# A change to a kernel

A Trainium2 kernel in Tile. Each change is traced through the code before it is run; then its result is given, and at the end why.

## The inputs

From the reference program:

~~~python
D_MODEL = 1024
BATCH = 1
SEQ = 256
DEPTH = 1
F32 = jnp.float32
MEM_LEN = 256
DIFF_HEADS = 8
DIFF_HEAD_DIM = 64
DIFF_V_DIM = 2 * DIFF_HEAD_DIM
ROPE_THETA = 500000.0
ROT_DIM = DIFF_HEAD_DIM // 4
Q_BLOCK = 128
GDN_HEADS = 8
GDN_HEAD_DIM = 128
CONV_WIDTH = 4
CHUNK = 64
MEM_HEADS = 4
MEM_HEAD_DIM = D_MODEL // MEM_HEADS
N_EXPERTS = 32
TOP_K = 4
EXPERT_FF = D_MODEL
SWIGLU_LIMIT = 7.0
SWIGLU_ALPHA = 1.702
EXPERT_BLOCK = 128
DEEPNORM_ALPHA = (2 * DEPTH) ** 0.25
DEEPNORM_BETA = (8 * DEPTH) ** -0.25
DIFF_QK_W = DIFF_HEADS * 2 * DIFF_HEAD_DIM
DIFF_V_W = DIFF_HEADS * DIFF_V_DIM
GDN_W = GDN_HEADS * GDN_HEAD_DIM
IN_SPLITS = (DIFF_QK_W, DIFF_QK_W, DIFF_V_W, GDN_W, GDN_W, GDN_W, GDN_W,
             GDN_HEADS, GDN_HEADS, D_MODEL, D_MODEL)
IN_PROJ_W = 3 * DIFF_QK_W + 4 * GDN_W + 2 * GDN_HEADS + 2 * D_MODEL
kernel_name = "hybrid_diffattn_gdn_moe_deepnorm"
~~~

The reference program's inputs, by name, type and shape:

~~~text
x: float32 [1, 256, 1024]
mem: float32 [1, 256, 1024]
positions: int32 [1, 256]
w_in: float32 [1, 1024, 9232]
diff_lambda_q1: float32 [1, 64]
diff_lambda_k1: float32 [1, 64]
diff_lambda_q2: float32 [1, 64]
diff_lambda_k2: float32 [1, 64]
diff_subln_g: float32 [1, 128]
w_diff_o: float32 [1, 1024, 1024]
gdn_conv_w: float32 [1, 4, 3072]
gdn_A_log: float32 [1, 8]
gdn_dt_bias: float32 [1, 8]
gdn_norm_g: float32 [1, 128]
w_gdn_o: float32 [1, 1024, 1024]
w_mix_o: float32 [1, 1024, 1024]
ln1_g: float32 [1, 1024]
ln1_b: float32 [1, 1024]
w_cq: float32 [1, 1024, 1024]
w_ck: float32 [1, 1024, 1024]
w_cv: float32 [1, 1024, 1024]
w_co: float32 [1, 1024, 1024]
ln2_g: float32 [1, 1024]
ln2_b: float32 [1, 1024]
w_router: float32 [1, 1024, 32]
b_router: float32 [1, 32]
w_exp_in: float32 [1, 32, 1024, 2048]
b_exp_in: float32 [1, 32, 2048]
w_exp_out: float32 [1, 32, 1024, 1024]
b_exp_out: float32 [1, 32, 1024]
ln3_g: float32 [1, 1024]
ln3_b: float32 [1, 1024]
~~~

## The kernel

This version passes the check below. Parts that the changes do not touch are left out, as marked.

~~~python
import math
from contextlib import ExitStack
import numpy as np
import concourse.bacc as bacc
import concourse.bass as bass
import concourse.tile as tile
from concourse import mybir
from concourse.bass_utils import run_bass_kernel_spmd
from concourse.masks import make_identity
from concourse._compat import with_exitstack
F32 = mybir.dt.float32
F32R = mybir.dt.float32r
BF16 = mybir.dt.bfloat16
I32 = mybir.dt.int32
U32 = mybir.dt.uint32
AF = mybir.ActivationFunctionType
OP = mybir.AluOpType
AX = mybir.AxisListType
P = 128
D = 1024
T = 256
NT = T // P
KT = D // P
E = 32
CAP = 64
HD = 8
NB = (2, 3, 3)
NRING = (3, 3, 3)
NG = 2
ND = 4
DP = 8
ALPHA = 2.0 ** 0.25
LAMBDA_INIT = 0.8 - 0.6 * math.exp(0.0)
NEG = -1.0e30
BIG = 3.0e38
ROPE_THETA = 500000.0
ROT = 16
DQ, DK, DV, GQ, GK, GV, GZ, GB, GA, GTA, GTB = (
    0, 1024, 2048, 3072, 4096, 5120, 6144, 7168, 7176, 7184, 8208)
@with_exitstack
def layer_kernel(ctx, tc, a, out, dbg=None):
    nc = tc.nc
    dbg = dbg or {}
    def probe(name, src):
        if name in dbg:
            nc.sync.dma_start(dbg[name], src)
    PSUM = bass.MemoryType.PSUM
    left, right = ExitStack(), ExitStack()
    def pool(stack, name, bufs=1, side="left"):
        return stack.enter_context(tc.tile_pool(name=name, bufs=bufs, side=side, reuse_waits="tile"))
    stP = ExitStack()
    pg = stP.enter_context(tc.tile_pool(name="pg", bufs=NB[0], space=PSUM))
    pj = stP.enter_context(tc.tile_pool(name="pj", bufs=NB[1], space=PSUM))
    pp = stP.enter_context(tc.tile_pool(name="pp", bufs=NB[2], space=PSUM))
    keep = pool(ctx, "keep")
    ring = pool(ctx, "ring", bufs=NRING[0])
    def gbank(name):
        return pg.tile([P, 512], F32, tag="pg", name=name)
    def jbank(name):
        return pj.tile([P, 512], F32, tag="pj", name=name)
    def bank(name):
        return pp.tile([P, 512], F32, tag="pp", name=name)
    def v4(ps):
        return ps.rearrange("p (u c) -> p u c", u=4)
    def v2(ps, n=2):
        return ps.rearrange("p (u c) -> p u c", u=2)
# ... lines 67 to 75 left out
    def wchunk(view, name, parts=1):
        w = ring.tile([P, 8, 512], F32, tag="ring", name=name)
        n = 512 // parts
        for c in range(0, 512, n):
            nc.sync.dma_start(w[:, :, c:c + n], view[:, :, c:c + n])
        return w
    def sq(name, half):
        return a[name][0].rearrange("(k p) n -> p k n", p=P)[:, :, half * 512:half * 512 + 512]
    def split_load(dst, src, name):
        h, l = dst
        raw = ring.tile([P, KT, T], F32, tag="ring", name=name + "raw")
        for q in range(2):
            ks = slice(4 * q, 4 * q + 4)
            nc.sync.dma_start(raw[:, ks], src[:, ks])
            if q == 0 and name == "xT":
                nc.sync.dma_start(feat, a["feat"])
        for q in range(2):
            ks = slice(4 * q, 4 * q + 4)
# ... lines 94 to 96 left out
    def hl_tile(p, tag, name):
        t = p.tile([P, 2, 8, T], F32R, tag=tag, name=name)
        return t[:, 0], t[:, 1]
    feat = wk.tile([P, 8 * 16 + 96 + 2], F32, name="feat")
# ... lines 101 to 103 left out
    rows = tp.tile([P, 16 + 256], F32, tag="u", name="rows")
    alog, dtb = rows[:, 0:8], rows[:, 8:16]
    lamv = rows[:, 16:272].rearrange("p (i d) -> p i d", i=4)
    posi = wk.tile([P, NT], I32, name="posi")
    xT = hl_tile(A0, "xT", "xT")
    xraw = split_load(xT, a["xT"], "xT")
    ws0 = [wchunk(w_in[0], "w_g00", 2)]
    nc.sync.dma_start(rows, a["rows"].to_broadcast([P, 16 + 256]))
    nc.sync.dma_start(posi, a["positions"].rearrange("o (t p) -> p (o t)", p=P))
    upper = wk.tile([P, P], F32, name="upper")
    nc.sync.dma_start(upper, a["masks"][:, 0:P])
    msk = mk.tile([P, 3 * P + 7 * 32], F32, name="msk")
    nc.sync.dma_start(msk, a["masks"][:, P:])
    ident = keep.tile([P, P], F32, name="ident")
    make_identity(nc, ident)
    iota_s = keep.tile([P, T], F32, name="iota_s")
    nc.gpsimd.iota(iota_s, pattern=[[1, T]], base=0, channel_multiplier=0,
                   allow_small_or_imprecise_dtypes=True)
    Gt = keep.tile([P, NT, E], F32, name="Gt")
    posm = keep.tile([P, NT, E], F32, name="posm")
    cnt_i = keep.tile([1, E], I32, name="cnt_i")
    ones = wk.tile([P, P], F32, name="ones")
    nc.gpsimd.memset(ones, 1.0)
    def rsqrt(p, v, n, tag, steps=3):
        h = p.tile([P, n], I32, tag=tag + "h", name=tag + "h")
        nc.vector.tensor_scalar(h, v.bitcast(I32), 1, None, op0=OP.arith_shift_right)
        s = p.tile([P, n], I32, tag=tag + "s", name=tag + "s")
        nc.vector.tensor_scalar(s, h, -1.0, float(0x5F3759DF), op0=OP.mult, op1=OP.add)
        y = s.bitcast(F32)
        t = p.tile([P, n], F32, tag=tag + "t", name=tag + "t")
        r = p.tile([P, n], F32, tag=tag + "r", name=tag + "r")
# ... lines 135 to 143 left out
    abT = tp.tile([16, T], F32, tag="th", name="abT")
# ... lines 145 to 148 left out
    ab = wk.tile([P, NT, 16], F32, name="ab")
    nc.vector.tensor_copy(ab, ps_ab2[:, 0:32].rearrange("p (t n) -> p t n", t=NT))
    nc.vector.tensor_scalar(convw, convw, 0.5, None, op0=OP.mult)
    def split(raw, shape, name):
        h = hl.tile(shape, F32R, tag="wh", name=name + "h")
        l = hl.tile(shape, F32R, tag="wl", name=name + "l")
        nc.scalar.activation(h, raw, AF.Copy)
        nc.vector.tensor_tensor(l, raw, h, op=OP.subtract)
        return h, l
    def proj_fm(ps, src, w, cb, name):
        h, l = split(w[:, :, cb * P:(cb + 1) * P], [P, KT, P], f"{name}{cb}")
        for k in range(KT):
            nc.tensor.matmul(ps, h[:, k, :], src[0][:, k, :], start=k == 0, stop=False)
            nc.tensor.matmul(ps, h[:, k, :], src[1][:, k, :], start=False, stop=False)
            nc.tensor.matmul(ps, l[:, k, :], src[0][:, k, :], start=False, stop=k == KT - 1)
# ... lines 164 to 177 left out
    def fm_chunk(src, view, name, half, done):
        w = wchunk(view, f"w_{name}{half}")
        def part(pr):
            ps = jbank(f"ps_{name}{half}{pr}")
            for j in range(2):
                proj_fm(ps[:, j * T:(j + 1) * T], src, w, pr * 2 + j, f"w{name}{half}")
            j0 = half * 4 + pr * 2
            done(slice(j0, j0 + 2), v2(ps))
        return [lambda: part(0), lambda: part(1)]
    def fm_pairs(src, view, name, done):
        for half in range(2):
            for part in fm_chunk(src, view(half), name, half, done):
                part()
    def gate_chunk(c):
        i, half = c // 2, c % 2
        return fm_chunk(xT, w_in[14 + c], f"gt{i}", half, lambda js, ps: nc.scalar.activation(
            gates[i][:, js, :], ps, AF.Tanh, scale=0.5))
    goT = hl_tile(A0, "goT", "goT")
    gates = [A0.tile([P, 8, T], F32, tag=f"gate{i}", name=f"gate{i}") for i in range(2)]
# ... lines 197 to 199 left out
    def split_evac(dst, hs, ts, ps, scale, name):
        h, l = dst[0][:, hs, ts], dst[1][:, hs, ts]
        nc.scalar.activation(h, ps, AF.Copy, scale=scale)
        nc.vector.scalar_tensor_tensor(l, ps, scale, h, op0=OP.mult, op1=OP.subtract)
    B32 = [slice(32 * b, 32 * b + 32) for b in range(4)]
    def cmask(i):
        return msk[:, None, 3 * P + 32 * i:3 * P + 32 * i + 32].to_broadcast([P, 4, 32])
    def c4(ps):
        return ps[:, 0:128].rearrange("p (u c) -> p u c", u=4)
    def turn(dst, src):
        nc.vector.transpose(dst.rearrange("p u c -> p (u c)"), src.rearrange("p u c -> p (u c)"))
    def diag(ps, l, r):
        for u in range(4):
            for b in range(4):
                nc.tensor.matmul(ps[B32[b], u * 32:u * 32 + 32], l[B32[b], u, :], r[B32[b], u, :],
                                 start=True, stop=True, tile_position=(32 * b, 32 * b))
    units = [(hl_, c) for hl_ in range(2) for c in range(2)]
    marks = []
    def gdn_proj(g, extra=()):
        res = []
        ws = [ws0.pop() if ws0 else wchunk(w_in[2 * g], f"w_g{g}0"), wchunk(w_in[2 * g + 1], f"w_g{g}1")]
        for i in range(3):
            dst = gp.tile([P, 2, T], F32, tag="qkv"[i] + "T", bufs=2, name=f"{'qkv'[i]}T{g}")
            u = tp.tile([P, 2, T], F32, tag="u", name=f"u{g}{i}")
# ... lines 224 to 235 left out
            th = tp.tile([P, 2, T], F32, tag="th", name=f"th{g}{i}")
# ... lines 237 to 241 left out
        zs = gp.tile([P, NT, 2 * P], F32, tag="zs", bufs=2, name=f"zs{g}")
# ... lines 243 to 248 left out
    def gdn_chain(g, QT, KTt, VT, zs):
        H = [2 * g, 2 * g + 1]
        Hs = slice(2 * g, 2 * g + 2)
        ps_n = gbank(f"ps_n{g}")
        for i, src in enumerate((QT, KTt)):
            s2 = tp.tile([P, 2, T], F32, tag="th", name=f"s2_{i}{g}")
# ... lines 255 to 260 left out
        ss = gp.tile([P, 2, NT, 2], F32, tag="ss", name=f"ss{g}")
# ... lines 262 to 265 left out
        bk = gp.tile([P, NT, 2], F32, tag="bk", name=f"bk{g}")
        nc.vector.tensor_tensor(bk, beta[:, :, Hs], rk, op=OP.mult)
        bk2 = gp.tile([P, NT, 2], F32, tag="bk2", name=f"bk2{g}")
        nc.vector.tensor_tensor(bk2, bk, rk, op=OP.mult)
        nbkg = gp.tile([P, 2], F32, tag="nbkg", name=f"nbkg{g}")
        nc.vector.scalar_tensor_tensor(nbkg, bk2[:, 1, :], -1.0, eG[:, 1, Hs], op0=OP.mult, op1=OP.mult)
        psT = gbank(f"psT{g}")
        for u, (hh, c) in enumerate(units):
            gcol = gdec[:, c, H[hh]:H[hh] + 1]
            sl = psT[:, u * P:(u + 1) * P]
            nc.tensor.matmul(sl, gcol.to_broadcast([P, P]), upper, start=True, stop=False)
            nc.tensor.matmul(sl, identb, m_decT, start=False, stop=True)
        qkT = gp.tile([P, 4, P], F32, tag="qkT", name=f"qkT{g}")
# ... lines 279 to 282 left out
        for u, (hh, c) in enumerate(units):
            gcol = gdec[:, c, H[hh]:H[hh] + 1]
            sl = psD[:, u * P:(u + 1) * P]
            nc.tensor.matmul(sl, gcol.to_broadcast([P, P]), upper, start=True, stop=False)
            nc.tensor.matmul(sl, identb, m_dec, start=False, stop=True)
        L = gp.tile([P, 4, P], F32, tag="L", name=f"L{g}")
# ... lines 289 to 298 left out
        Lc, Rc, Tc = (gp.tile([P, 4, 32], F32, tag=n, name=f"{n}{g}") for n in ("Lc", "Rc", "Tc"))
        for b in range(4):
            if b % 2:
                nc.vector.tensor_copy(Lc[B32[b]], L[B32[b], :, B32[b]])
            else:
                nc.scalar.activation(Lc[B32[b]], L[B32[b], :, B32[b]], AF.Copy)
        turn(Rc, Lc)
# ... lines 306 to 309 left out
        R = gp.tile([P, 4, P], F32, tag="R", name=f"R{g}")
# ... lines 311 to 314 left out
        kx = gp.tile([P, 4, P], F32, tag="kx", name=f"kx{g}")
        for u, (hh, c) in enumerate(units):
            s = eGl[:, 0, H[hh]:H[hh] + 1] if c == 0 else nbkg[:, hh:hh + 1]
            nc.scalar.activation(kx[:, u, :], ps_k[:, u * P:(u + 1) * P], AF.Copy, scale=s)
        ps_v = gbank(f"ps_v{g}")
        for u, (hh, c) in enumerate(units):
            nc.tensor.transpose(ps_v[:, u * P:(u + 1) * P], VT[:, hh, c * P:(c + 1) * P], ident)
        vb = gp.tile([P, 4, P], F32, tag="vb", name=f"vb{g}")
# ... lines 323 to 330 left out
        for n in range(4):
            p1 = gbank(f"p1_{g}_{n}")
            diag(p1, Lc, Rc)
            W = gp.tile([P, 4, 32], F32, tag="W", name=f"W{g}_{n}")
# ... lines 335 to 346 left out
        W = gp.tile([P, 4, 32], F32, tag="W", name=f"W{g}_4")
# ... lines 348 to 361 left out
        T6 = gp.tile([P, 4, 64], F32, tag="T6", name=f"T6{g}")[0:64]
# ... lines 363 to 365 left out
        W6 = gp.tile([P, 4, 64], F32, tag="W6", name=f"W6{g}")[0:64]
# ... lines 367 to 371 left out
        go = gp.tile([P, NT, 2, P], F32, tag="go", name=f"go{g}")
# ... lines 373 to 378 left out
        vw = gp.tile([P, 4, P], F32, tag="vw", name=f"vw{g}")
# ... lines 380 to 386 left out
        S = gp.tile([P, 2, P], F32, tag="T6", name=f"S{g}")
# ... lines 388 to 397 left out
        v1 = gp.tile([P, 2, P], F32, tag="W6", name=f"v1{g}")
# ... lines 399 to 407 left out
        gss = gp.tile([P, NT, 2], F32, tag="gss", name=f"gss{g}")
        for c in range(NT):
            for hh in range(2):
                j = tp.tile([P, P], F32, tag="same", bufs=1, name=f"gj{g}{c}{hh}")
                nc.scalar.activation(j, go[:, c, hh, :], AF.Square, accum_out=gss[:, c, hh:hh + 1])
        rq2 = gp.tile([P, NT, 2], F32, tag="rq2", name=f"rq2{g}")
# ... lines 414 to 417 left out
        gsc = gp.tile([P, NT, 2], F32, tag="gsc", name=f"gsc{g}")
# ... lines 419 to 428 left out
    def diff_v(g2):
        w = wchunk(w_in[12 + g2], f"w_dv{g2}")
        dv = dp.tile([P, NT, 512], F32, tag="dv", bufs=1, name=f"dv{g2}")
        pss = proj_tm(xT, w, 0, 512, f"dv{g2}")
        for t in range(NT):
            nc.scalar.activation(dv[:, t], pss[t], AF.Copy)
        return dv
    def diff_qk(g):
        w = wchunk(w_in[8 + g], f"w_d{g}")
        dT = dp.tile([P, 4, T], F32, tag="dT", bufs=1, name=f"dT{g}")
        pss = proj_tm(xT, w, 0, 512, f"d{g}")
        for t in range(NT):
            nm = f"d{g}{t}"
            tok = dp.tile([P, 512], F32, tag="tok", name="tok" + nm)
            nc.scalar.activation(tok, pss[t], AF.Copy)
            v = tok.rearrange("p (g d) -> p g d", d=64)
            t1, t2 = v[:, :, 0:8], v[:, :, 8:16]
            cb = cos[:, t, None, :].to_broadcast([P, 8, 8])
            sb = sin[:, t, None, :].to_broadcast([P, 8, 8])
            r4 = dp.tile([P, 4, 8, 8], F32, tag="r4", bufs=1, name="r4" + nm)
            nc.vector.tensor_tensor(r4[:, 0], t1, cb, op=OP.mult)
# ... lines 450 to 461 left out
    def diff_attn(g, dT, dv):
        do = dp.tile([P, NT, 2, P], F32, tag="do", bufs=1, name=f"do{g}")
        dss = dp.tile([P, NT, 2], F32, tag="dss", bufs=1, name=f"dss{g}")
        for hh in range(2):
            h = 2 * g + hh
            ex = dp.tile([P, 2, 2, T], F32, tag="ex", name=f"ex{h}")
            mx = dp.tile([P, 2, 2], F32, tag="mx", name=f"mx{h}")
            se = dp.tile([P, 2, 2], F32, tag="se", name=f"se{h}")
            for c in range(2):
                ps = bank(f"ps_s{h}{c}")
                rows = slice(c * 64, c * 64 + 64)
                q, k = dT[rows, hh], dT[rows, 2 + hh]
                nc.tensor.matmul(ps[:, 0:P], q[:, 0:P], k[:, 0:P], start=True, stop=False)
                nc.tensor.matmul(ps[:, 0:P], identb, m_causal, start=False, stop=True)
# ... lines 476 to 494 left out
            pT = dp.tile([P, 3, P], F32, tag="pT", name=f"pT{h}")
# ... lines 496 to 501 left out
            for t in range(NT):
                j = tp.tile([P, P], F32, tag="same", bufs=1, name=f"dj{h}{t}")
# ... lines 504 to 514 left out
    with tc.issue_after(marks[1].ins), tc.issue_after(marks[0].ins):
        beta = wk.tile([P, NT, HD], F32, name="beta")
        gdec = wk.tile([P, NT, HD], F32, name="gdec")
# ... lines 518 to 520 left out
        spx = wk.tile([P, NT, HD], F32, name="spx")
        spa = wk.tile([P, NT, HD], F32, name="spa")
        spu = wk.tile([P, NT, HD], F32, name="spu")
        nc.vector.tensor_tensor(spx, ab[:, :, 8:16], dtb[:, None, :].to_broadcast([P, NT, HD]), op=OP.add)
        nc.vector.tensor_scalar(spa, spx, -1.0, None, op0=OP.mult)
        nc.vector.tensor_tensor(spa, spa, spx, op=OP.min)
# ... lines 527 to 534 left out
        nc.vector.scalar_tensor_tensor(gdec, spx, 0.0, gdec, op0=OP.max, op1=OP.add)
        nc.vector.scalar_tensor_tensor(gdec, gdec, -1.0, alog[:, None, :].to_broadcast([P, NT, HD]),
                                       op0=OP.mult, op1=OP.mult)
        ps_c = gbank("ps_c")
# ... lines 539 to 541 left out
        Gc = wk.tile([P, NT, HD], F32, name="Gc")
        Gn = wk.tile([P, NT, HD], F32, name="Gn")
        eG = wk.tile([P, NT, HD], F32, name="eG")
        eGl = wk.tile([P, NT, HD], F32, name="eGl")
# ... lines 546 to 551 left out
        identb = wk.tile([P, P], BF16, name="identb")
        nc.scalar.activation(identb, ident, AF.Copy)
        addm = wk.tile([P, 3, P], BF16, name="addm")
# ... lines 555 to 557 left out
        lprod = tp.tile([P, 2, 64], F32, tag="th", name="lprod")
        nc.vector.tensor_tensor(lprod[:, 0, :], lamv[:, 0, :], lamv[:, 1, :], op=OP.mult)
        nc.vector.tensor_tensor(lprod[:, 1, :], lamv[:, 2, :], lamv[:, 3, :], op=OP.mult)
        lsum = wk.tile([P, 2], F32, name="lsum")
        nc.vector.tensor_reduce(lsum, lprod, axis=AX.X, op=OP.add)
        nc.scalar.activation(lsum, lsum, AF.Exp)
        nlam = wk.tile([P, 1], F32, name="nlam")
# ... lines 565 to 567 left out
        posf = wk.tile([P, NT], F32, name="posf")
        nc.vector.tensor_copy(posf, posi)
        invf = np.power(np.float32(ROPE_THETA), -np.arange(0, ROT, 2, dtype=np.float32) / np.float32(ROT))
        ang = wk.tile([P, NT, 8], F32, name="ang")
        for i in range(8):
            nc.vector.tensor_scalar(ang[:, :, i], posf, float(invf[i]), None, op0=OP.mult)
        rr = wk.tile([P, NT, 8], F32, name="rr")
        rn = wk.tile([P, NT, 8], F32, name="rn")
        MAGIC = 12582912.0
        TWO_PI = 2.0 * math.pi
# ... lines 578 to 588 left out
        PI_LO = 3.1415925
        nc.vector.tensor_scalar(rr, rr, PI_LO, -PI_LO, op0=OP.min, op1=OP.max)
        nc.vector.tensor_scalar(rn, rn, PI_LO, -PI_LO, op0=OP.min, op1=OP.max)
        sin = wk.tile([P, NT, 8], F32, name="sin")
        cos = wk.tile([P, NT, 8], F32, name="cos")
# ... lines 594 to 596 left out
    for g in range(4):
# ... lines 598 to 602 left out
        if g < 3:
            cur = gdn_proj(g + 1, gate_chunk(g) if g < NG else ())
    for c in range(NG, 4):
        for part in gate_chunk(c):
# ... lines 607 to 614 left out
    def load_ln(name, p, tag):
        gb = p.tile([P, 2, D], F32, tag=tag, bufs=1, name=name + "_gb")
        nc.gpsimd.dma_start(gb[:, 0], a[name + "_g"].to_broadcast([P, D]))
        nc.gpsimd.dma_start(gb[:, 1], a[name + "_b"].to_broadcast([P, D]))
        return gb
    memT = hl_tile(mp_, "memT", "memT")
    xt = mp_.tile([P, NT, D], F32, tag="xt", name="xt")
    nc.gpsimd.dma_start(xt, a["x"][0].rearrange("(t p) d -> p t d", p=P))
    wr = mp_.tile([P, KT, E], F32, name="wr")
    br = mp_.tile([P, E], F32, name="br")
    wrs = mp_.tile([P, 2, E], F32, name="wrs")
    wrb = mp_.tile([P, KT, E], F32, name="wrb")
    lsum = mp_.tile([P, E], F32, name="lsum_r")
    lshift = mp_.tile([P, E], F32, name="lshift")
    lgx = mp_.tile([P, NT, E + 4], F32, name="lgx")
    m8 = mp_.tile([P, NT, 8], F32, name="m8")
    Mk = mp_.tile([P, NT, E], F32, name="Mk")
    rest = mp_.tile([P, NT, E + 4], F32, name="rest")
    nm = mp_.tile([P, NT], F32, name="nm")
    s4 = mp_.tile([P, NT], F32, name="s4")
    mT = hl_tile(mq_, "mT", "mT")
    mkT = mq_.tile([P, 8, T], F32, name="mkT")
    ln1 = load_ln("ln1", mq_, "ln")
    def merge_a(js, ps):
        nc.vector.scalar_tensor_tensor(gates[0][:, js, :], gates[0][:, js, :], 1.0, ps, op0=OP.add, op1=OP.mult)
    def merge_b(js, ps):
        g0, g1 = gates[0][:, js, :], gates[1][:, js, :]
        nc.vector.scalar_tensor_tensor(g1, g1, 1.0, ps, op0=OP.add, op1=OP.mult)
        nc.vector.tensor_tensor(g0, g0, g1, op=OP.add)
        split_evac(mT, js, slice(0, T), g0, 0.5, "mT")
# ... lines 645 to 648 left out
    ring2 = pool(ctx, "ring2", bufs=NRING[1])
    x2 = late.tile([P, NT, D], F32, name="x2")
    acc = late.tile([P, NT, D], F32, name="acc")
    ln2T = late.tile([P, KT, 2], F32, name="ln2T")
    nc.gpsimd.dma_start(ln2T, a["ln2_T"])
    def moments(p, halves, tag):
        mv = p.tile([P, NT, 2], F32, tag="ln_mv", name=tag + "_mv")
        for t in range(NT):
            nc.vector.bn_aggr(mv[:, t], halves[:, t].rearrange("p a b -> p (a b)"))
        ve = p.tile([P, NT], F32, tag="ln_ve", name=tag + "_ve")
        nc.vector.tensor_scalar(ve, mv[:, :, 1], 1e-5, None, op0=OP.add)
        rs = rsqrt(p, ve, NT, "ln")
        nb = p.tile([P, NT], F32, tag="ln_nb", name=tag + "_nb")
        nc.vector.scalar_tensor_tensor(nb, mv[:, :, 0], -1.0, rs, op0=OP.mult, op1=OP.mult)
        return rs, nb
    def residual(src, wname, res, dst, done=None):
        st = wk.tile([P, NT, 2, 6], F32, tag="ln_st", name=wname + "st")
# ... lines 666 to 677 left out
    def turned(src, half, done):
        for t in range(NT):
            ps = bank(f"ps_turn{t}")
            for u in range(4):
                k = half * 4 + u
                nc.tensor.transpose(ps[:, u * P:(u + 1) * P], src[:, t, k * P:(k + 1) * P], ident)
            done(slice(half * 4, half * 4 + 4), slice(t * P, (t + 1) * P), v4(ps))
# ... lines 685 to 695 left out
    mv_ = mq_.tile([P, NT, D], F32, tag="ln", name="mv_")
# ... lines 697 to 704 left out
    b1 = late.tile([3 * E, 2 * D], BF16, name="b1")
    sel3 = late.tile([3 * E, E], BF16, name="sel3")
    braw = ring2.tile([3 * E, 2 * D], F32, tag="ring2", name="braw")
    for i in range(3):
        rows = slice(i * E, (i + 1) * E)
        nc.gpsimd.dma_start(braw[rows, :], a["b_exp_in"][0])
        nc.scalar.activation(sel3[rows, :], ident[rows, rows], AF.Copy)
    nc.scalar.activation(b1, braw, AF.Copy)
    for i in (1, 2):
        for j in range(i, 3):
            rows = slice(j * E, (j + 1) * E)
            nc.vector.tensor_tensor(braw[rows, :], braw[rows, :], b1[rows, :], op=OP.subtract)
            nc.scalar.activation(b1[rows, :], braw[rows, :], AF.Copy)
    nc.gpsimd.dma_start(wr, a["w_router"][0].rearrange("(k p) e -> p k e", p=P))
    nc.gpsimd.dma_start(br, a["b_router"].to_broadcast([P, E]))
    nc.vector.tensor_tensor(wrb, wr, ln2T[:, :, 1:2].to_broadcast([P, KT, E]), op=OP.mult)
    nc.vector.tensor_tensor(wr, wr, ln2T[:, :, 0:1].to_broadcast([P, KT, E]), op=OP.mult)
    nc.vector.tensor_reduce(wrs[:, 0], wr.rearrange("p k e -> p e k"), axis=AX.X, op=OP.add)
    nc.vector.tensor_reduce(wrs[:, 1], wrb.rearrange("p k e -> p e k"), axis=AX.X, op=OP.add)
# ... lines 724 to 728 left out
    cqT = mp_.tile([P, 8, T], F32, tag="xt", name="cqT")
    coT = hl_tile(mp_, "memT", "coT")
    def cross(h):
# ... lines 732 to 736 left out
        mx = tp.tile([P, 2], F32, tag="cmx", name=f"cmx{h}")
        se = tp.tile([P, 2], F32, tag="cse", name=f"cse{h}")
        ex = tp.tile([P, 2, T], F32, tag="u", name=f"cex{h}")
# ... lines 740 to 751 left out
        pT = tp.tile([P, 2, T], F32, tag="th", name=f"cpT{h}")
# ... lines 753 to 766 left out
    x2T = mp_.tile([P, 8, T], F32, tag="xt", name="x2T")
    ps_lg = [gbank(f"ps_lg{t}") for t in range(NT)]
    def router(half):
        turned(x2, half, lambda ks, ts, ps: nc.scalar.activation(x2T[:, ks, ts], ps, AF.Copy))
        for t in range(NT):
            for k in range(half * 4, half * 4 + 4):
                nc.tensor.matmul(ps_lg[t][:, 0:E], x2T[:, k, t * P:(t + 1) * P], wr[:, k, :], start=k == 0,
                                 stop=k == KT - 1)
# ... lines 775 to 803 left out
    nc.vector.reciprocal(s4, s4)
    nc.vector.tensor_tensor(Gt, Gt, s4[:, :, None].to_broadcast([P, NT, E]), op=OP.mult)
    nc.vector.tensor_copy(cnt_i, ps[0:1, 128:128 + E])
    probe("Gt", Gt)
# ... lines 808 to 811 left out
    pg = ctx.enter_context(tc.tile_pool(name="pg2", bufs=2, space=PSUM))
    pp = ctx.enter_context(tc.tile_pool(name="pp2", bufs=4, space=PSUM))
    px = ctx.enter_context(tc.tile_pool(name="px2", bufs=2, space=PSUM))
    stE = ExitStack()
    md = pool(stE, "md", bufs=2, side="right")
    ring3 = pool(ctx, "ring3")
    RINGS = [(ring2, "ring2")] * 3 + [(ring, "ring"), (ring3, "r0"), (ring3, "r1"), (ring, "ring"), (ring, "ring"),
                                      (ring3, "r2"), (ring3, "r3")]
    nslot, last = [0], [None]
    def slot(shape, name):
        p, tag = RINGS[nslot[0] % len(RINGS)]
        nslot[0] += 1
        return p.tile(shape, F32, tag=tag, name=name)
    def fetch(dst, view):
        with tc.issue_after(last[0].ins) if last[0] and nslot[0] <= len(RINGS) else ExitStack():
            last[0] = nc.sync.dma_start(dst, view)
    def echunk(shape, view, name, parts=1):
        w = slot(shape, name)
        r = shape[1] // parts
        for k in range(0, shape[1], r):
            fetch(w[:, k:k + r], view[:, k:k + r])
        return w
    w1v = a["w_exp_in"][0].rearrange("e (c k p) n -> e c p k n", k=2, p=P)
    w2v = a["w_exp_out"][0].rearrange("e (c k p) n -> e c p k n", k=4, p=P)
    def w1_views(e):
        return [([P, 2, 2 * D], w1v[e, c]) for c in range(4)]
    def w2_views(e):
        return [([P, 4, D], w2v[e, c]) for c in range(2)]
    BRANCH = (mybir.EngineType.PE, mybir.EngineType.DVE, mybir.EngineType.Activation)
    class Main:
        n, J, W = CAP, 2, 512
        def gate(self, name):
            return gbank(name)
        def bank(self, name):
            return bank(name)
        def tile(self, name):
            return md.tile([P, self.W], F32, tag="h", bufs=3, name=name)
    class Extra(Main):
        n, J, W = 32, 4, 256
        def gate(self, name):
            return px.tile([P, 512], F32, tag="px", name=name)
        bank = gate
        def tile(self, name):
            return md.tile([P, self.W], F32, tag="hx", bufs=3, name=name)
    main, extra = Main(), Extra()
    def gather(v, xg, oh, n, name):
        per = min(KT, 512 // n)
        for k0 in range(0, KT, per):
            ps = v.bank(name + f"p{k0}")
            for k in range(k0, k0 + per):
                for t in range(NT):
                    nc.tensor.matmul(ps[:, (k - k0) * n:(k - k0 + 1) * n], x2[:, t, k * P:(k + 1) * P],
                                     oh[:, t, :], start=t == 0, stop=t == NT - 1)
            for k in range(k0, k0 + per):
                sl = ps[:, (k - k0) * n:(k - k0 + 1) * n]
                if k % 2:
                    nc.vector.tensor_scalar(xg[:, k], sl, ln2T[:, k, 0:1], ln2T[:, k, 1:2], op0=OP.mult, op1=OP.add)
                else:
                    nc.scalar.activation(xg[:, k], sl, AF.Identity, scale=ln2T[:, k, 0:1], bias=ln2T[:, k, 1:2])
    def expert_in(v, e, xg, chunks, nm):
        n, W = v.n, v.W
        ps2 = v.gate("pgt" + nm), v.gate("pup" + nm)
        sel = sel3[:, e:e + 1].to_broadcast([3 * E, n])
        for i, ps in enumerate(ps2):
            for j in range(v.J):
                nc.tensor.matmul(ps[j * n:(j + 1) * n, :W], sel, b1[:, i * D + j * W:i * D + (j + 1) * W],
                                 start=True, stop=False)
        for c, w in enumerate(chunks):
            for i, ps in enumerate(ps2):
                for kk in range(2):
                    for j in range(v.J):
                        nc.tensor.matmul(ps[j * n:(j + 1) * n, :W], xg[:, 2 * c + kk, :],
                                         w[:, kk, i * D + j * W:i * D + (j + 1) * W],
                                         start=False, stop=c == 3 and kk == 1)
        return ps2
    def expert_act(v, ps2, at, nm):
        W = v.W
        pgt, pup = ps2[0][:, :W], ps2[1][:, :W]
        hg, th, hu = v.tile("hg" + nm), v.tile("th" + nm), v.tile("hu" + nm)
        nc.vector.tensor_scalar(hg, pgt, 7.0, None, op0=OP.min)
        nc.scalar.activation(th, hg, AF.Tanh, scale=0.851)
        nc.vector.scalar_tensor_tensor(hg, th, 1.0, hg, op0=OP.add, op1=OP.mult)
        nc.vector.tensor_scalar(hu, pup, 7.0, -7.0, op0=OP.min, op1=OP.max)
        nc.vector.scalar_tensor_tensor(hu, hu, 1.0, hg, op0=OP.add, op1=OP.mult)
        pt = v.bank("pt" + nm)
        for u in range(W // P):
            nc.tensor.transpose(pt[:, u * P:(u + 1) * P], hu[:, u * P:(u + 1) * P], ident)
        nc.scalar.activation(at, pt[:, :W], AF.Copy, scale=0.5)
    def expert_out(v, at, w2, swap, nm):
        n, J, W = v.n, v.J, v.W
        U = W // P
        at = at.rearrange("p (u c) -> p u c", c=P)
        py = v.bank("py" + nm)
        for c, w in enumerate(w2):
            for kk in range(4):
                k = 4 * c + kk
                for j in range(J):
                    hf = J - 1 - j if swap else j
                    nc.tensor.matmul(py[j * n:(j + 1) * n, :W], at[:, k % U, (k // U) * n:(k // U + 1) * n],
                                     w[:, kk, hf * W:(hf + 1) * W], start=k == 0, stop=k == KT - 1)
        return py[:, :W]
    def add_out(v, ct, y, rows, t, cols, nm):
        pc = v.bank(f"pc{t}" + nm)[:, :cols.stop - cols.start]
        nc.tensor.matmul(pc, ct[rows, t * P:(t + 1) * P], y[rows], start=True, stop=True)
        nc.vector.tensor_tensor(acc[:, t, cols], acc[:, t, cols], pc, op=OP.add)
    def gate_rows(v, og, ct, nm):
        ps = v.bank("pct" + nm)
        for t in range(NT):
            nc.tensor.transpose(ps[:, t * P:(t + 1) * P], og[:, t], ident)
        nc.vector.tensor_copy(ct, ps[:, :T])
    def extra_in(e, w1, base, at, ct, nm):
        n, J = extra.n, extra.J
        oh = md.tile([P, NT, n], F32, tag="ohx", bufs=1, name="oh" + nm)
        og = extra.tile("og" + nm)
        og4 = og.rearrange("p (t j n) -> p t j n", t=NT, j=J)
        xg = md.tile([P, KT, n], F32, tag="xgx", bufs=1, name="xg" + nm)
        nc.vector.tensor_tensor(oh, posm[:, :, e:e + 1].to_broadcast([P, NT, n]),
                                iota_s[:, None, base:base + n].to_broadcast([P, NT, n]), op=OP.is_equal)
        for t in range(NT):
            nc.vector.tensor_tensor(og4[:, t], oh[:, t, None, :].to_broadcast([P, J, n]),
                                    Gt[:, t, e:e + 1, None].to_broadcast([P, J, n]), op=OP.mult)
        gather(extra, xg, oh, n, "xg" + nm)
        gate_rows(extra, og.rearrange("p (t s) -> p t s", t=NT), ct, nm)
        ps2 = expert_in(extra, e, xg, w1, nm)
        expert_act(extra, ps2, at, nm)
    def extra_out(at, ct, w2, nm):
        extra_add(expert_out(extra, at, w2, False, nm), ct, nm)
    def extra_add(py, ct, nm):
        n, J, W = extra.n, extra.J, extra.W
        y = extra.tile("y" + nm)
        nc.scalar.activation(y, py, AF.Copy)
        for t in range(NT):
            for j in range(J):
                add_out(extra, ct, y, slice(j * n, (j + 1) * n), t, slice(j * W, (j + 1) * W), nm)
    def extra_tiles(nm):
        return (md.tile([P, 256], F32, tag="atx", bufs=1, name="at" + nm),
                md.tile([P, T], F32, tag="ctx", bufs=1, name="ct" + nm))
    def overflow_in(e, cnt, w1, w2):
        state = extra_tiles(f"x{e}")
        with tc.If(cnt > CAP):
            with tc.If(cnt > CAP + 32):
                for base in range(CAP + 32, T, 32):
                    nm = f"x{e}_{base}"
                    extra_in(e, w1, base, *state, nm)
                    extra_out(*state, w2, nm)
            extra_in(e, w1, CAP, *state, f"x{e}")
        return state
    def overflow_again(e):
        cnt = nc.values_load(cnt_i[0:1, e:e + 1], engines=BRANCH + (mybir.EngineType.Pool,))
        def again(nm, shape, view):
            w = ring3.tile(shape, F32, tag="r3", name="again" + nm)
            nc.gpsimd.dma_start(w, view)
            return w
        def block(base):
            nm = f"z{e}_{base}"
            state = extra_tiles(nm)
            extra_in(e, (again(nm, s, w) for s, w in w1_views(e)), base, *state, nm)
            py = expert_out(extra, state[0], (again(nm, s, w) for s, w in w2_views(e)), False, nm)
            extra_add(py, state[1], nm)
        with tc.If(cnt > CAP):
            block(CAP)
            with tc.If(cnt > CAP + 32):
                for base in range(CAP + 32, T, 32):
                    block(base)
    def overflow_out(e, cnt, state, w2):
        with tc.If(cnt > CAP):
            extra_out(*state, w2, f"x{e}")
    def prepare(pr):
        e = 2 * pr
        oh = md.tile([P, NT, 2, CAP], F32, tag="oh2", bufs=1, name=f"oh{pr}")
        og = md.tile([P, NT, 3, CAP], F32, tag="og2", bufs=1, name=f"og{pr}")
        for t in range(NT):
            nc.vector.tensor_tensor(oh[:, t], posm[:, t, e:e + 2, None].to_broadcast([P, 2, CAP]),
                                    iota_s[:, None, 0:CAP].to_broadcast([P, 2, CAP]), op=OP.is_equal)
        xg = md.tile([P, KT, 2 * CAP], F32, tag="xg", bufs=1, name=f"xg{pr}")
        gather(main, xg, oh.rearrange("p t n s -> p t (n s)"), 2 * CAP, f"xg{pr}")
        for t in range(NT):
            nc.vector.tensor_tensor(og[:, t, 0:2], oh[:, t], Gt[:, t, e:e + 2, None].to_broadcast([P, 2, CAP]),
                                    op=OP.mult)
            nc.vector.tensor_copy(og[:, t, 2], og[:, t, 0])
        return xg, og
    nxt = prepare(0)
    def acc_start():
        gb = slot([P, 3, D], "ln2_b2")
        fetch(gb[:, 0], a["ln2_g"].to_broadcast([P, D]))
        fetch(gb[:, 1], a["ln2_b"].to_broadcast([P, D]))
        ln2, b2 = gb[:, 0:2], gb[:E, 2]
        fetch(b2, a["b_exp_out"][0])
        ps = bank("ps_gT")
        for t in range(NT):
            nc.tensor.transpose(ps[:E, t * P:(t + 1) * P], Gt[:, t], ident)
        gT = main.tile("gT")[:E, :T]
        nc.scalar.activation(gT, ps[:E, :T], AF.Copy)
        for t in range(NT):
            nc.vector.scalar_tensor_tensor(acc[:, t], x2[:, t], ALPHA, ln2[:, 0], op0=OP.mult, op1=OP.mult)
            nc.vector.scalar_tensor_tensor(acc[:, t], ln2[:, 1], ALPHA, acc[:, t], op0=OP.mult, op1=OP.add)
            for half in range(2):
                hs = slice(half * 512, half * 512 + 512)
                ps = bank(f"ps_b2{t}{half}")
                nc.tensor.matmul(ps, gT[:, t * P:(t + 1) * P], b2[:, hs], start=True, stop=True)
                nc.vector.tensor_tensor(acc[:, t, hs], acc[:, t, hs], ps, op=OP.add)
    for pr in range(E // 2):
        xg, og = nxt
        Y = [md.tile([P, 512], F32, tag=f"Y{i}", bufs=1, name=f"Y{i}_{pr}") for i in range(2)]
        for i in range(2):
            e = 2 * pr + i
            w1 = [echunk(sh, view, f"w1_{e}_{c}") for c, (sh, view) in enumerate(w1_views(e))]
            w2 = [echunk(sh, view, f"w2_{e}_{c}", 4 if (e, c) == (E - 1, 1) else 1) for c, (sh, view) in enumerate(w2_views(e))]
            nm = f"{e}"
            cnt = nc.values_load(cnt_i[0:1, e:e + 1], engines=BRANCH)
            ps2 = expert_in(main, e, xg[:, :, i * CAP:(i + 1) * CAP], w1, nm)
            state = overflow_in(e, cnt, w1, w2) if e >= ND else None
            at = main.tile("at" + nm)
            expert_act(main, ps2, at, nm)
            py = expert_out(main, at, w2, i == 1, nm)
            for j in range(2):
                rows = slice(j * CAP, (j + 1) * CAP)
                if e == E - 1 and j == 0:
                    nc.vector.tensor_copy(Y[j ^ i][rows, :], py[rows, :])
                else:
                    nc.scalar.activation(Y[j ^ i][rows, :], py[rows, :], AF.Copy)
            if i == 1:
                cts = [md.tile([P, T], F32, tag=f"ct{j}", bufs=1, name=f"ct{j}_{pr}") for j in range(2)]
                for j in range(2):
                    gate_rows(main, og[:, :, j:j + 2].rearrange("p t a s -> p t (a s)"), cts[j], f"{pr}_{j}")
                if pr + 1 < E // 2:
                    nxt = prepare(pr + 1)
            if e == 0:
                acc_start()
            if e >= ND:
                overflow_out(e, cnt, state, w2)
        for t in range(NT):
            for half in range(2):
                add_out(main, cts[half], Y[half], slice(0, P), t, slice(half * 512, half * 512 + 512), f"{half}_{pr}")
        if pr == DP:
            for e in range(ND):
                overflow_again(e)
    ln3 = slot([P, 2, D], "ln3")
    nc.sync.dma_start(ln3[:, 0], a["ln3_g"].to_broadcast([P, D]))
    nc.sync.dma_start(ln3[:, 1], a["ln3_b"].to_broadcast([P, D]))
    st = md.tile([P, NT, 2, 6], F32, tag="ln_st", bufs=1, name="ln3st")
    for half in range(2):
        for t in range(NT):
            nc.vector.bn_stats(st[:, t, half], acc[:, t, half * 512:half * 512 + 512])
    rs, nb = moments(md, st, "ln3")
    for t in range(NT):
        for half in range(2):
            hs = slice(half * 512, half * 512 + 512)
            y = acc[:, t, hs]
            nc.scalar.activation(y, y, AF.Identity, scale=rs[:, t:t + 1], bias=nb[:, t:t + 1])
            nc.vector.tensor_tensor(y, y, ln3[:, 0, hs], op=OP.mult)
            nc.vector.tensor_tensor(y, y, ln3[:, 1, hs], op=OP.add)
            nc.sync.dma_start(out[0, t * P:(t + 1) * P, hs], y)
    stE.close()
def masks():
    p, f = np.arange(P)[:, None], np.arange(P)[None]
    q, c = p % 32, np.arange(32)[None]
    def level(s):
        return (q // (2 * s) == c // (2 * s)) & (q // s % 2 == 0) & (c // s % 2 == 1)
    low1 = (q // 2 == c // 2) & (q % 2 == 1) & (c % 2 == 0)
    parts = [f >= p, f < p, f >= p, f > p, q == c, -1 * level(1), -1 * low1] + [level(s) for s in (2, 4, 8, 16)]
    return np.ascontiguousarray(np.concatenate([np.asarray(m, np.float32) for m in parts], 1))
_PLAIN = ["x", "positions", "w_diff_o", "w_gdn_o", "w_mix_o", "ln1_g", "ln1_b", "w_cq", "w_ck", "w_cv", "w_co",
          "ln2_g", "ln2_b", "w_router", "b_router", "w_exp_in", "b_exp_in", "w_exp_out", "b_exp_out", "ln3_g",
          "ln3_b"]
def layout(inputs):
    arr = {n: np.ascontiguousarray(inputs[n]) for n in _PLAIN}
    fm = lambda v, n: np.ascontiguousarray(v.T.reshape(KT, P, n).transpose(1, 0, 2))
    arr["xT"] = fm(np.asarray(inputs["x"])[0], T)
    arr["memT"] = fm(np.asarray(inputs["mem"])[0], T)
    arr["ln2_T"] = fm(np.concatenate([inputs["ln2_g"], inputs["ln2_b"]]), 2)
    arr["masks"] = masks()
    cw = np.asarray(inputs["gdn_conv_w"])[0]
    w = np.asarray(inputs["w_in"])[0]
    c = lambda o, g: np.arange(o + 256 * g, o + 256 * g + 256)
    cols = []
    for g in range(4):
        cols += [c(GQ, g), c(GK, g), c(GV, g), c(GZ, g)]
    for g in range(4):
        cols += [c(DQ, g), c(DK, g)]
    cols += [np.arange(DV, DV + D), np.arange(GTA, GTA + 2 * D)]
    cols = np.concatenate(cols)
    arr["w_in"] = np.ascontiguousarray(w[:, cols].reshape(KT, P, 18, 512).transpose(2, 1, 0, 3))
    arr["feat"] = np.ascontiguousarray(np.concatenate([
        w[:, GB:GB + 16].reshape(KT, P, 16).transpose(1, 0, 2).reshape(P, 128),
        cw.reshape(4, 24, P).transpose(2, 1, 0).reshape(P, 96),
        np.asarray(inputs["gdn_norm_g"]).T, np.asarray(inputs["diff_subln_g"]).T], 1))
    arr["rows"] = np.ascontiguousarray(np.concatenate([np.asarray(inputs[n]) for n in (
        "gdn_A_log", "gdn_dt_bias", "diff_lambda_q1", "diff_lambda_k1", "diff_lambda_q2", "diff_lambda_k2")], 1))
    return arr
def build(arr, dbg_shapes=None):
    nc = bacc.Bacc("TRN2", target_bir_lowering=False, num_devices=1)
    a = {n: nc.dram_tensor(f"in_{n}_dram", v.shape, mybir.dt.from_np(v.dtype), kind="ExternalInput").ap()
         for n, v in arr.items()}
    out = nc.dram_tensor("out_0_dram", (1, T, D), F32, kind="ExternalOutput").ap()
    dbg = {n: nc.dram_tensor(f"dbg_{n}", s, F32, kind="ExternalOutput").ap()
           for n, s in (dbg_shapes or {}).items()}
    with tile.TileContext(nc) as tc:
        layer_kernel(tc, a, out, dbg)
    return nc
def kernel(**inputs):
    arr = layout(inputs)
    nc = build(arr)
    r = run_bass_kernel_spmd(nc, [{f"in_{n}_dram": v for n, v in arr.items()}], core_ids=[0])
    return r.results[0]["out_0_dram"]
~~~

## The check

Each version is built for the chip and then run in the instruction-level simulator with its race detector on. The run must end, and the outputs must be finite and agree with the reference within bounds. A version can fail by a data race, a semaphore race, a deadlock, NaN or inf, wrong values, a read of memory that it has not written, or a refusal by the build. The simulator fills memory that was never written with NaN and refuses most reads of bytes that still belong to an earlier tile. Tile gives a tile its slot at its first write; tiles of one tag take their slots in the order in which the code first writes them, while other ready work may be reordered; a deadlock over slots is found when the kernel is built. The race detector takes semaphore waits and drains, with what follows from them, as order. Queue order serves between TensorE's matmuls and transposes, except in the row-tile case below; on another engine it does not order a compute instruction's write after an earlier compute instruction's read, whatever the distance. It also counts as data races, when nothing orders them, two engines on one PSUM bank and 32-partition quadrant, reads included; two matmuls from different row tiles of one tiling mode into one bank and quadrant; and two Pool instructions in which different Q7 cores both read or both write the same 16 partitions, the cores being counted from each operand's start partition. A wait on an engine's compute instruction covers its earlier compute instructions. Most reads of SBUF or PSUM bytes last written under another tensor's name are refused, padding included.

## Change 1, to the kernel above

~~~diff
--- before.py
+++ after.py
@@ -1015,6 +1015,10 @@
         Y = [md.tile([P, 512], F32, tag=f"Y{i}", bufs=1, name=f"Y{i}_{pr}") for i in range(2)]
         for i in range(2):
             e = 2 * pr + i
+            if e == E - 1:
+                ln3 = slot([P, 2, D], "ln3")
+                nc.sync.dma_start(ln3[:, 0], a["ln3_g"].to_broadcast([P, D]))
+                nc.sync.dma_start(ln3[:, 1], a["ln3_b"].to_broadcast([P, D]))
             w1 = [echunk(sh, view, f"w1_{e}_{c}") for c, (sh, view) in enumerate(w1_views(e))]
             w2 = [echunk(sh, view, f"w2_{e}_{c}", 4 if (e, c) == (E - 1, 1) else 1) for c, (sh, view) in enumerate(w2_views(e))]
             nm = f"{e}"
@@ -1026,14 +1030,12 @@
             py = expert_out(main, at, w2, i == 1, nm)
             for j in range(2):
                 rows = slice(j * CAP, (j + 1) * CAP)
-                if e == E - 1 and j == 0:
-                    nc.vector.tensor_copy(Y[j ^ i][rows, :], py[rows, :])
-                else:
-                    nc.scalar.activation(Y[j ^ i][rows, :], py[rows, :], AF.Copy)
-            if i == 1:
+                nc.scalar.activation(Y[j ^ i][rows, :], py[rows, :], AF.Copy)
+            if i == 0:
                 cts = [md.tile([P, T], F32, tag=f"ct{j}", bufs=1, name=f"ct{j}_{pr}") for j in range(2)]
                 for j in range(2):
                     gate_rows(main, og[:, :, j:j + 2].rearrange("p t a s -> p t (a s)"), cts[j], f"{pr}_{j}")
+            if i == 1:
                 if pr + 1 < E // 2:
                     nxt = prepare(pr + 1)
             if e == 0:
@@ -1046,9 +1048,6 @@
         if pr == DP:
             for e in range(ND):
                 overflow_again(e)
-    ln3 = slot([P, 2, D], "ln3")
-    nc.sync.dma_start(ln3[:, 0], a["ln3_g"].to_broadcast([P, D]))
-    nc.sync.dma_start(ln3[:, 1], a["ln3_b"].to_broadcast([P, D]))
     st = md.tile([P, NT, 2, 6], F32, tag="ln_st", bufs=1, name="ln3st")
     for half in range(2):
         for t in range(NT):
~~~

### Trace

1. Hunks in order.
 - Hunk 1: at `e == E - 1` (pr=15, i=1), `slot([P, 2, D], "ln3")` and two `nc.sync` DMAs now come before the expert's chunks. Touches `nslot`, the `RINGS` rotation and tag `ring`.
 - Hunk 2a: the `j == 0` copy of `py` into `Y` for e=31 moves from VectorE to ScalarE. Touches one `pp` bank and tag `Y1`.
 - Hunk 2b: `cts` and both `gate_rows` calls move from `i == 1` to `i == 0`. Touches tags `ct0`, `ct1`, the reads of `og2`, and two `pp` banks.
 - Hunk 2c: `prepare(pr + 1)` stays under its own `if i == 1:`.
 - Hunk 3: the old `ln3` load after the loop is removed.

2. Slot numbers. Each expert takes 4 + 2 = 6 slots, and `acc_start` takes one after e=0's six. So e=0 has 0 to 5, `ln2_b2` has 6, and for e >= 1 the chunks start at 1 + 6e. For e=1 that is 7 to 12, for e=16 it is 97 to 102, and for e=30 it is 181 to 186. The counter stands at 187 when `ln3` is now taken. 187 % 10 = 7, so the tag is `ring`. Expert 31 then gets 188 (`r2`), 189 (`r3`), 190 to 192 (`ring2`) and 193 (`ring`). Formerly it got 187 to 192, and `ln3` got 193, also `ring`. The total number of slots is unchanged.

3. Do the sizes fit under the shifted tags? `w1` chunks are 2*2048*4 = 16 KiB, `w2` chunks are 4*1024*4 = 16 KiB, and `ln3` is 2*1024*4 = 8 KiB. Every tag involved already holds 16 KiB tiles from earlier trips (8 is `r2`, 9 is `r3`, 10 is `ring2`, 13 is `ring`). No tag's maximum grows, so no SBUF space is added.

4. Could `ln3`, which lives to the end of the kernel, starve tag `ring` and deadlock? The tag has `NRING[0]` = 3 buffers. Its late tiles, in code order, are 176, 177, 183, 186, 187 and 193. Tile 187 needs the buffer of 177, which is chunk 2 of e=29's `w1` (175 to 180). That is read by `expert_in` and `overflow_in` of e=29, both earlier in the code. Tile 193, the second `w2` chunk of e=31, needs the buffer of 183, a `w1` chunk of e=30, also read only by earlier code. Tile 186 is e=30's last `w2` chunk and keeps its own buffer. Nothing first-written after 193 carries tag `ring`, so holding `ln3` blocks nobody. Every wait points backward in the code.

5. Other tags for e=31: 188 in `r2` follows 178 (e=29), 189 in `r3` follows 179 (e=29), and 190, 191 and 192 in `ring2` follow 180, 181 and 182 (e=29 and e=30). All have readers before e=31. `overflow_again` uses `r3` at pr=8, far earlier, with the counter still unshifted there. The `issue_after` in `fetch` applies only while `nslot[0] <= len(RINGS)`, so it does not involve these loads.

6. Is every byte of `ln3` written before it is read, under its own name? The DMAs fill `ln3[:, 0]` and `ln3[:, 1]`, the whole tile. The readers are `nc.vector.tensor_tensor(y, y, ln3[:, 0, hs], op=OP.mult)` and the add with `ln3[:, 1, hs]`, after the loop. The condition `e == E - 1` holds exactly once, so the Python name is bound. The Trainium skill, on DMA, says data has landed only at the full semaphore count; Tile generates that wait from the tile dependence, not from queue position. The If blocks of e=31 lie between load and read but neither contain the load nor rewrite the tile.

7. Hunk 2a: `nc.scalar.activation(Y[j ^ i][rows, :], py[rows, :], AF.Copy)` with e=31, j=0 writes Y[1] rows 0 to 63 from `py` rows 0 to 63. ScalarE may read PSUM and write SBUF, both in fp32. The j=1 copy reads rows 64 to 127 on the same engine. One engine now reads the bank where two did, so no new cross-engine PSUM pair appears. `add_out` reads Y on TensorE, a tracked dependence on ScalarE.

8. Is `og` ready at i=0? `prepare(0)` runs before the loop, and for pr >= 1 the pair's `og` comes from `prepare(pr)` at i=1 of the previous pair. `nxt` is unpacked at `xg, og = nxt`. `og[:, t, 0:2]` and `og[:, t, 2]` are all written there, so slices 0:2 and 1:3 are complete. The 128 columns of each slice remain [e, e+1] for ct0 and [e+1, e] for ct1, matching the row layout of Y0 and Y1. Nothing computed by e or e+1 enters `gate_rows`, so the values do not change.

9. Are `ct0` and `ct1`, one buffer each, overwritten too soon? For pr=1, the DVE `tensor_copy` in `gate_rows` at i=0 needs the release of pr=0's `cts`. Their readers are the `add_out` matmuls at the end of pr=0, which precede it in the code; the same holds at pr=8 and pr=15. For pr=0 there is no predecessor. The release wait on TensorE is generated by Tile. The next `prepare` overwrites `og2` after `gate_rows` in the code, and now with a longer gap.

10. PSUM order in `pp` (4 buffers): for even e it is now pt, py, pct, pct; for odd e it is pt, py, then the gather banks (none at e=31), then the four pc banks of the pair's `add_out` calls. `py` is drained by the Y copies before the first pct transposes are traced, and each pct is drained by its own `tensor_copy`. At e=0 `acc_start` follows with ps_gT and ps_b2. No tile is held while a later one of the same tag is needed for its release. The overflow blocks use `px`, apart from this pool. A `pp` bank changes owner only through Tile's release wait, so the PSUM collision warning of the Trainium skill is met.

11. Do the longer-lived `ct` tiles meet the If blocks? Between i=0 and the final `add_out` lie `overflow_out` of e and `overflow_in` and `overflow_out` of e+1. They write `ctx`, `atx`, `hx`, `ohx`, `xgx` and `acc`, none of them `ct0` or `ct1`. `acc` updates keep their order relative to the pair's `add_out`. A branch taken or skipped leaves `ct` untouched.

12. Weighing: no step left a fault. The riskiest new access is the `ln3` load into tag `ring` ahead of e=31's weights. It is closed by `RINGS[nslot[0] % len(RINGS)]` giving 187 and 193 the buffers of tiles whose last readers belong to experts 29 and 30. The earlier `ct` write is closed by the previous pair's `add_out` calls standing before it in the code. The forecast is that the version passes.

Verdict before the run: it passes the check (chance of passing: 95 in 100).

### Result

The version passed the check.

## Why change 1 passed

A near version deadlocked:

~~~text
DeadlockException: Deadlock detected!
Tile w2_31_0_43802 (needed by I-43803, InstDMACopy from kernel.py::827) is waiting for a slot of tag 'ring2' of pool 'ring2' (bufs=3); all of that tag's slots are held by ln3_42605, w1_31_2_43798, w1_31_3_43800.
If the tiles on a line above must be live at the same time, raise bufs= for their tag or give some of them another tag.
  line 1113, in kernel: nc = build(arr)
  line 1108, in build: with tile.TileContext(nc) as tc:
~~~

From that version to this one:

~~~diff
--- before.py
+++ after.py
@@ -1013,11 +1013,11 @@
     for pr in range(E // 2):
         xg, og = nxt
-        if pr == E // 2 - 1:
-            ln3 = slot([P, 2, D], "ln3")
-            nc.sync.dma_start(ln3[:, 0], a["ln3_g"].to_broadcast([P, D]))
-            nc.sync.dma_start(ln3[:, 1], a["ln3_b"].to_broadcast([P, D]))
         Y = [md.tile([P, 512], F32, tag=f"Y{i}", bufs=1, name=f"Y{i}_{pr}") for i in range(2)]
         for i in range(2):
             e = 2 * pr + i
+            if e == E - 1:
+                ln3 = slot([P, 2, D], "ln3")
+                nc.sync.dma_start(ln3[:, 0], a["ln3_g"].to_broadcast([P, D]))
+                nc.sync.dma_start(ln3[:, 1], a["ln3_b"].to_broadcast([P, D]))
             w1 = [echunk(sh, view, f"w1_{e}_{c}") for c, (sh, view) in enumerate(w1_views(e))]
             w2 = [echunk(sh, view, f"w2_{e}_{c}", 4 if (e, c) == (E - 1, 1) else 1) for c, (sh, view) in enumerate(w2_views(e))]
@@ -1032,5 +1032,5 @@
                 rows = slice(j * CAP, (j + 1) * CAP)
                 nc.scalar.activation(Y[j ^ i][rows, :], py[rows, :], AF.Copy)
-            if i == (pr < E // 2 - 1):
+            if i == 0:
                 cts = [md.tile([P, T], F32, tag=f"ct{j}", bufs=1, name=f"ct{j}_{pr}") for j in range(2)]
                 for j in range(2):
~~~

The change could most easily have broken in the slot rotation. `ln3` is held until after the loop, and, for an expert with `e >= ND`, its six chunks must be live together: `overflow_in` opens one `tc.If(cnt > CAP)` whose body reads `w1` in `extra_in` and, in the nested If, `w2` in `extra_out`. Tile schedules an If as a unit, so no `w1` chunk of that expert is released before its `w2` chunks are loaded.

Placed under `if e == E - 1:`, `ln3` takes counter 187, index 7 of `RINGS`, tag `ring`. Expert 31 then takes 188 (`r2`), 189 (`r3`), 190 to 192 (`ring2`) and 193 (`ring`). That fills all three `ring2` buffers and uses two of three in `ring`, `ln3` included.

The near version took `ln3` before expert 30, at 181, index 1, tag `ring2`. Expert 31 still needed 190, 191 and 192 there. Its message says so: `w2_31_0` waits on `ring2`, held by `ln3`, `w1_31_2` and `w1_31_3`. Four tiles had to share three buffers.

The message gives the slot rule; the If as the reason the two `w1` chunks stay held is likely, from the code and Tile's scheduling rule. The near version's other differing line, the `cts` condition, does not touch these tags.

On a chip. No chip run of this version is shown, and a pass in the simulator leaves that open.

The trace in hindsight. Steps 4 and 5 decided it. The recount agrees: 187 is `ring`, 190 to 192 are `ring2` after 180 to 182, and 193 follows 183. Step 4 left out that the If in `overflow_in` ties all six chunks of an expert together, so it never counted `ring2` for expert 31 as three live tiles in three buffers; its backward-pointing waits still hold, since `ln3` sits in `ring`. The result settles the doubts over `ln3`, the earlier `ct` tiles and the `pp` order for the checker. No deciding line was left out.

To carry over. When a long-lived tile is moved within a rotating slot sequence, work out the tag it now lands on and count it with every tile that one If block keeps live together, against that tag's buffers.
